# A change to a kernel

A Trainium2 kernel in Tile. Each change is traced through the code before it is run; then its result is given, and at the end why.

## The inputs

From the reference program:

~~~python
D_MODEL = 2048
BATCH = 1
SEQ = 512
DEPTH = 1
GRID_W = 64
MIX_DIM = D_MODEL
CONV_DIM = MIX_DIM // 2
NA_HEADS = 16
NA_HEAD_DIM = 64
NA_DIM = NA_HEADS * NA_HEAD_DIM
CONV_K = 31
WIN_H = 8
WIN_W = 16
IN_COLS = 2 * CONV_DIM + 3 * NA_DIM
D_FF = 5632
FFN_K = 3
EPS = 1e-6
kernel_name = "hybrid_conformer_conv_natten_convffn"
_drawn_inputs = setup_inputs
def setup_inputs(seed: int = 0) -> dict:
    key = jax.random.key(seed)
    ks = jax.random.split(key, 18)
    L = DEPTH
    def nrm(k, shape, scale):
        return jax.random.normal(k, shape, jnp.float32) * scale
    return {
        "x": nrm(ks[0], (BATCH, SEQ, D_MODEL), 1.0),
        "attn_norm_g": 1.0 + nrm(ks[1], (L, D_MODEL), 0.02),
        "w_in": nrm(ks[2], (L, D_MODEL, IN_COLS), D_MODEL ** -0.5),
        "conv_dw_w": nrm(ks[3], (L, CONV_K, CONV_DIM), CONV_K ** -0.5),
        "conv_dw_b": nrm(ks[4], (L, CONV_DIM), 0.02),
        "conv_ln_g": 1.0 + nrm(ks[5], (L, CONV_DIM), 0.02),
        "conv_ln_b": nrm(ks[6], (L, CONV_DIM), 0.02),
        "rpb": nrm(ks[7], (L, NA_HEADS, 2 * WIN_H - 1, 2 * WIN_W - 1), 0.1),
        "conv_out_g": 1.0 + nrm(ks[8], (L, CONV_DIM), 0.02),
        "na_out_g": 1.0 + nrm(ks[9], (L, NA_DIM), 0.02),
        "w_out": nrm(ks[10], (L, MIX_DIM, D_MODEL), MIX_DIM ** -0.5),
        "ffn_norm_g": 1.0 + nrm(ks[11], (L, D_MODEL), 0.02),
        "w_up": nrm(ks[12], (L, D_MODEL, 2 * D_FF), D_MODEL ** -0.5),
        "ffn_dw_w": nrm(ks[13], (L, FFN_K, 2 * D_FF), FFN_K ** -0.5),
        "ffn_dw_b": nrm(ks[14], (L, 2 * D_FF), 0.02),
        "w_down": nrm(ks[15], (L, D_FF, D_MODEL), D_FF ** -0.5),
        "final_norm_g": 1.0 + nrm(ks[16], (D_MODEL,), 0.02),
    }
def setup_inputs(seed=0):
    import zlib
    import numpy as np
    out = dict(_drawn_inputs(seed))
    spreads = {}
    factors = {'conv_dw_b': 2.711,
     'conv_ln_g': 4.234,
     'conv_ln_b': 4.912,
     'conv_out_g': 5.575,
     'na_out_g': 5.259,
     'ffn_norm_g': 5.03,
     'ffn_dw_b': 5.051,
     'final_norm_g': 2.902}
    for name, (base, spread) in spreads.items():
        noise = np.random.default_rng([zlib.crc32(name.encode()), seed]).standard_normal(out[name].shape)
        drawn = base * np.exp(spread * noise) if base else spread * noise
        out[name] = __import__('jax').numpy.asarray(drawn.astype(out[name].dtype))
    for name, factor in factors.items():
        out[name] = (out[name] * factor).astype(out[name].dtype)
    return out
~~~

## The kernel

This version passes the check below.

~~~python
from contextlib import ExitStack, contextmanager
import numpy as np
import concourse.bass as bass
import concourse.tile as tile
from concourse import mybir
from concourse.masks import make_identity
from concourse._compat import with_exitstack
F32 = mybir.dt.float32
F32R = mybir.dt.float32r
AF = mybir.ActivationFunctionType
ALU = mybir.AluOpType
AX = mybir.AxisListType
P = 128
D = 2048
S = 512
GW = 64
CONV = 1024
HEADS = 16
DH = 64
NA = 1024
CK = 31
WH = 8
WW = 16
FF = 5632
EPS = 1e-6
KD = D // P
NC_ = CONV // P
NP_ = HEADS // 2
NF = FF // P
U = 8
PAD = CK // 2
KW = 32
BLK = 16
NB = GW // BLK
KC0 = [0, 8, 24, 32]
H = S // 2
CH = 4
NCH = NF // CH
NT = 79
NR = 9
NEG = -1.0e30
ORDER = "aaaqqaqaaaqqaqqq"
NORM_AT = 5
PCOLS = [("g1", KD), ("dww", NC_ * CK), ("dwb", NC_), ("lng", NC_), ("lnb", NC_), ("cog", NC_),
         ("nag", NC_), ("g2", KD), ("fww", 2 * NF * 3), ("fwb", 2 * NF), ("g3", KD)]
POFF = {}
_o = 0
for _n, _w in PCOLS:
    POFF[_n] = _o
    _o += _w
NPAR = _o
@with_exitstack
def layer(ctx: ExitStack, tc: tile.TileContext, xT, w_in, w_out, w_up, w_down, par, tab, out):
    nc = tc.nc
    consts = ctx.enter_context(tc.tile_pool(name="consts", bufs=1))
    wpool = ctx.enter_context(tc.tile_pool(name="w", bufs=3))
    tp = ctx.enter_context(tc.tile_pool(name="t", bufs=NT))
    sm = ctx.enter_context(tc.tile_pool(name="sm", bufs=2))
    dram = ctx.enter_context(tc.tile_pool(name="dram", bufs=1, space=bass.MemoryType.DRAM))
    psm = ctx.enter_context(tc.tile_pool(name="psm", bufs=3, space=bass.MemoryType.PSUM))
    psa = ctx.enter_context(tc.tile_pool(name="psa", bufs=1, space=bass.MemoryType.PSUM))
    @contextmanager
    def shifted(by):
        at = tc.cur_priority
        tc.cur_priority = max(at + by, 0)
        yield
        tc.cur_priority = at + (tc.cur_priority - max(at + by, 0))
    def t2(name, dt=F32):
        return tp.tile([P, S], dt, tag="t2k", name=name)
    def t4(shape, name):
        return wpool.tile(shape, F32, tag="raw", name=name, bufs=NR)
    prm = consts.tile([P, NPAR], F32, name="prm")
    nc.sync.dma_start(prm, par)
    def pc(name, i):
        o = POFF[name] + i
        return prm[:, o:o + 1]
    ones = consts.tile([P, P], F32, name="ones")
    nc.vector.memset(ones, 1.0)
    ident = consts.tile([P, P], F32, name="ident")
    make_identity(nc, ident)
    def raw_unit(src, n):
        raw = t4([P, U * P], "raw")
        return raw, nc.sync.dma_start(raw[:, :n], src)
    def parts(raw, n):
        hi = wpool.tile([P, U * P], F32R, tag="whi", name="whi")
        lo = wpool.tile([P, U * P], F32R, tag="wlo", name="wlo")
        i = nc.scalar.activation(hi[:, :n], raw[:, :n], AF.Copy)
        j = nc.vector.tensor_sub(lo[:, :n], raw[:, :n], hi[:, :n].bitcast(F32))
        return hi, lo, i, j
    def unit(src, n):
        return parts(raw_unit(src, n)[0], n)[:2]
    def mm3(ps, w, wk, mh, ml, start, stop):
        hi, lo = w[:2]
        a = slice(wk * P, (wk + 1) * P)
        nc.tensor.matmul(ps, hi[:, a], mh, start=start, stop=False)
        nc.tensor.matmul(ps, hi[:, a], ml, start=False, stop=False)
        return nc.tensor.matmul(ps, lo[:, a], mh, start=False, stop=stop)
    steps = []
    def tick(behind):
        while steps:
            try:
                with tc.issue_after(behind.ins):
                    next(steps[0])
                return
            except StopIteration:
                steps.pop(0)
    def split(src, g, name):
        h, l = t2(name + "h", F32R), t2(name + "l", F32R)
        nc.scalar.activation(h, src, AF.Copy, scale=g)
        nc.vector.scalar_tensor_tensor(l, src, g, h.bitcast(F32), op0=ALU.mult, op1=ALU.subtract)
        return h, l
    def sum_sq(acc, src, first, to=slice(0, S)):
        if first:
            nc.scalar.activation(acc, src, AF.Square)
        else:
            q = t2("sq")[:, to]
            nc.scalar.activation(q, src, AF.Square)
            nc.vector.tensor_add(acc, acc, q)
    def rsqrt_steps(acc, n, name, to=slice(0, S), keep=True):
        m = (to.stop - to.start) // P
        ps = psa.tile([P, 2, S], F32, tag="sc", name="st")[:, 0]
        for i in range(m):
            nc.tensor.matmul(ps[:, i:i + 1], acc[:, to.start + i * P:to.start + (i + 1) * P], ones[:, 0:1],
                             start=True, stop=True)
        v, r, y = (sm.tile([P, S // P], F32, tag="rs" + c, name="rs" + c)[:, :m] for c in "vry")
        nc.vector.tensor_scalar(v, ps[:, :m], 1.0 / n, EPS, op0=ALU.mult, op1=ALU.add)
        nc.scalar.activation(r, v, AF.Sqrt)
        nc.vector.reciprocal(r, r)
        nc.vector.tensor_mul(y, v, r)
        nc.vector.tensor_mul(y, y, r)
        nc.vector.tensor_scalar(y, y, -0.5, 1.5, op0=ALU.mult, op1=ALU.add)
        nc.vector.tensor_mul(y, y, r)
        dg = t2("dg")
        for i in range(m):
            nc.vector.tensor_scalar(dg[:, i * P:(i + 1) * P], ident, y[:, i:i + 1], None, op0=ALU.mult)
        yield
        ps = psa.tile([P, 2, S], F32, tag="sc", name="st")[:, 0]
        nc.tensor.matmul(ps[:, :m * P], ones, dg[:, :m * P], start=True, stop=True)
        if not keep:
            return ps[:, :m * P]
        res = t2(name)
        nc.scalar.activation(res[:, to], ps[:, :m * P], AF.Copy)
        return res
    def rsqrt_of(*a, **k):
        g = rsqrt_steps(*a, **k)
        while True:
            try:
                next(g)
            except StopIteration as e:
                return e.value
    xs, x1, early = [], [], []
    acc1 = t2("acc1")
    pin = tc.keep_in_program_order
    first = [w_in[n, :, u * U * P:(u + 1) * U * P] for u in range(KD // U) for n in (NC_, 0)]
    for k in range(KD):
        x1.append(t2("x"))
        last = pin(nc.sync.dma_start(x1[k], xT[k]))
        h, l = t2("xh", F32R), t2("xl", F32R)
        pin(nc.scalar.activation(h, x1[k], AF.Copy, scale=pc("g1", k)))
        pin(nc.vector.scalar_tensor_tensor(l, x1[k], pc("g1", k), h.bitcast(F32), op0=ALU.mult, op1=ALU.subtract))
        xs.append((h, l))
        if k in (0, 2, 6, 15):
            raw, i = raw_unit(first[len(early)], U * P)
            pin(i)
            w = parts(raw, U * P)
            pin(w[2])
            pin(w[3])
            early.append(w[:2])
    early = [early[0], early[2], early[1], early[3]]
    rstd, late = [], []
    def stats1():
        for k in range(KD):
            sum_sq(acc1, x1[k], k == 0)
        for _ in range(3):
            yield
        rstd.append((yield from rsqrt_steps(acc1, D, "rstd1")))
    steps.append(stats1())
    def project(n):
        ps = psm.tile([P, S], F32, tag="mm", name="pj")
        for u in range(KD // U):
            w = early.pop(0) if early else unit(w_in[n, :, u * U * P:(u + 1) * U * P], U * P)
            for k in range(U):
                kk = u * U + k
                m = mm3(ps, w, k, xs[kk][0], xs[kk][1], kk == 0, kk == KD - 1)
            tick(m)
            while late:
                late.pop()()
        return ps
    ys, ypair = [], []
    def glu(i):
        pg, pv = project(NC_ + i), project(i)
        late.append(lambda: gated(i, pg, pv))
    def gated(i, pg, pv):
        g = t2("gate")
        nc.vector.tensor_mul(g, pg, rstd[0])
        nc.scalar.activation(g, g, AF.Sigmoid)
        nc.vector.tensor_mul(g, g, rstd[0])
        h = t2("ch")
        nc.vector.tensor_mul(h, pv, g)
        with shifted(600):
            if i % 2 == 0:
                ypair.append(t4([P, 2, S], "y"))
            y = ypair[-1][:, i % 2]
            o = POFF["dww"] + i * CK
            nc.vector.tensor_scalar(y, h, prm[:, o + PAD:o + PAD + 1], pc("dwb", i), op0=ALU.mult, op1=ALU.add)
            for j in range(CK):
                if j != PAD:
                    a, b = max(PAD - j, 0), S + min(PAD - j, 0)
                    nc.vector.scalar_tensor_tensor(y[:, a:b], h[:, a + j - PAD:b + j - PAD], prm[:, o + j:o + j + 1],
                                                   y[:, a:b], op0=ALU.mult, op1=ALU.add)
            ys.append(y)
    def group_a():
        acc = t2("acc")
        nc.vector.tensor_add(acc, ys[0], ys[1])
        for i in range(2, NC_):
            nc.vector.tensor_add(acc, acc, ys[i])
        ps = psa.tile([P, 2, S], F32, tag="sc", name="st")[:, 0]
        nc.tensor.matmul(ps, ones, acc, start=True, stop=True)
        mu = t2("mu")
        nc.vector.tensor_scalar(mu, ps, 1.0 / CONV, None, op0=ALU.mult)
        acc = t2("acc")
        for i in range(NC_):
            nc.vector.tensor_sub(ys[i], ys[i], mu)
            sum_sq(acc, ys[i], i == 0)
        r = rsqrt_of(acc, CONV, "rln")
        acc = t2("acc")
        for i in range(NC_):
            nc.vector.tensor_mul(ys[i], ys[i], r)
            nc.scalar.activation(ys[i], ys[i], AF.Silu, scale=pc("lng", i), bias=pc("lnb", i))
            sum_sq(acc, ys[i], i == 0)
        r = rsqrt_of(acc, CONV, "ra")
        for i in range(NC_):
            nc.vector.tensor_mul(ys[i], ys[i], r)
    aos = []
    acc_na = t2("accna")
    def grid(t, c0, w):
        return t.rearrange("p (r c) -> p r c", c=GW)[:, :, c0:c0 + w]
    def qkv(p):
        got = []
        for j, nm in enumerate("qkv"):
            ps = project(2 * NC_ + j * NP_ + p)
            if nm == "q":
                t = t2(nm)
                by = "p (r b c) -> p r b c"
                nc.vector.tensor_mul(t.rearrange("p (b r c) -> p r b c", b=NB, r=WH),
                                     ps.rearrange(by, b=NB, r=WH), rstd[0].rearrange(by, b=NB, r=WH))
            elif nm == "k":
                t = t2(nm)
                nc.vector.tensor_mul(t, ps, rstd[0])
            else:
                t = [t2("vw").rearrange("p (b k) -> p b k", b=2) for _ in range(NB // 2)]
                for b in range(NB):
                    nc.vector.tensor_mul(t[b // 2][:, b % 2].rearrange("p (r c) -> p r c", c=KW), grid(ps, KC0[b], KW),
                                         grid(rstd[0], KC0[b], KW))
            got.append(t)
        return got
    def attend(p, q, k, v):
        hps = [slice(j * DH, (j + 1) * DH) for j in range(2)]
        vt = []
        for half in range(2):
            ps = psa.tile([P, 4, P], F32, tag="tr", name="trv", bufs=2)
            for c in range(4):
                nc.tensor.transpose(ps[:, c, :], v[half][:, c // 2, c % 2 * P:(c % 2 + 1) * P], ident)
            t = t2("vt").rearrange("p (c k) -> p c k", c=4)
            nc.scalar.activation(t, ps, AF.Copy)
            vt.append(t)
        po = psa.tile([P, S], F32, tag="po", name="po")
        soft = []
        def scores(b0):
            both = psa.tile([P, 2, 2, 2 * P], F32, tag="sc", name="sc")
            for i in range(2):
                b = b0 + i
                for j, hp in enumerate(hps):
                    m = nc.tensor.matmul(both[:, j, i, :], q[hp, b * P:(b + 1) * P], grid(k, KC0[b], KW)[hp],
                                         start=True, stop=True)
                    if i or j:
                        pin(m)
            for j in range(2):
                tb = t2("tab").rearrange("p (i k) -> p i k", i=2)
                i = nc.sync.dma_start(tb, tab[2 * p + j][:, b0 // 2:b0 // 2 + 2])
                if p == 0:
                    pin(i)
                s = t2("s").rearrange("p (i k) -> p i k", i=2)
                nc.vector.scalar_tensor_tensor(s, both[:, j], DH ** -0.5, tb, op0=ALU.mult, op1=ALU.add)
                nm = sm.tile([P, 2], F32, tag="nm", name="nm")
                nc.vector.tensor_reduce(nm, s, axis=AX.X, op=ALU.max, negate=True)
                su = sm.tile([P, 2], F32, tag="su", name="su")
                for i in range(2):
                    nc.scalar.activation(s[:, i], s[:, i], AF.Exp, bias=nm[:, i:i + 1], accum_out=su[:, i:i + 1])
                nc.vector.reciprocal(su, su)
                for i in range(2):
                    nc.scalar.activation(s[:, i], s[:, i], AF.Copy, scale=su[:, i:i + 1])
                soft.append(s)
        pts = []
        def turn():
            pts.clear()
            for j in range(2):
                s = soft.pop(0)
                ps = psa.tile([P, 4, P], F32, tag="tr", name="trp", bufs=2)
                for i in range(2):
                    for ch in range(2):
                        m = nc.tensor.transpose(ps[:, 2 * i + ch, :], s[:, i, ch * P:(ch + 1) * P], ident)
                        if i or j or ch:
                            pin(m)
                pt = t2("pt").rearrange("p (c k) -> p c k", c=4)
                nc.scalar.activation(pt, ps, AF.Copy)
                pts.append(pt)
        def values(b0):
            for i in range(2):
                b = b0 + i
                for ch in range(2):
                    for j in (1, 0):
                        hp = hps[j]
                        m = nc.tensor.matmul(grid(po, b * BLK, BLK)[hp], vt[b // 2][:, 2 * (b % 2) + ch, hp],
                                             pts[j][:, 2 * i + ch, :], start=(ch == 0), stop=(ch == 1))
                        if (i, ch, j) != (0, 0, 1):
                            pin(m)
        yield
        scores(0)
        yield
        yield
        scores(2)
        turn()
        yield
        values(0)
        yield
        turn()
        yield
        values(2)
        ao = t2("ao")
        nc.scalar.activation(ao, po, AF.Copy)
        aos.append(ao)
        sum_sq(acc_na, ao, p == 0)
        yield
    p, n = -1, 0
    for step in ORDER:
        if step == "a":
            if n < 2:
                with tc.issue_after(last.ins):
                    glu(n)
            else:
                glu(n)
            n += 1
            continue
        p += 1
        steps.append(attend(p, *qkv(p)))
        if p == NORM_AT:
            with shifted(50):
                group_a()
    x2 = []
    for d in range(KD):
        xk = t2("x2")
        nc.sync.dma_start(xk, xT[d])
        x2.append(xk)
    def out_half(half, m, after=None):
        for d in range(KD):
            w = unit(w_out[half, d], U * P)
            ps = psm.tile([P, S], F32, tag="mm", name="po2")
            for k in range(U):
                i = mm3(ps, w, k, m[k][0], m[k][1], k == 0, k == U - 1)
            nc.vector.tensor_add(x2[d], x2[d], ps)
            tick(i)
            if after:
                after(d)
    ma = [split(ys[i], pc("cog", i), "ma") for i in range(NC_)]
    mb = []
    def norm_b():
        r = yield from rsqrt_steps(acc_na, NA, "rna")
        for i in range(NP_):
            nc.vector.tensor_mul(aos[i], aos[i], r)
            mb.append(split(aos[i], pc("nag", i), "mb"))
    steps.append(norm_b())
    out_half(0, ma)
    assert not steps
    acc2 = t2("acc2")
    xd = [dram.tile([P, S], F32, name=f"x2d{d}") for d in range(KD)]
    comb = [[] for _ in range(7)]
    def halves(src, c):
        t = t2("xc", F32R)
        nc.scalar.activation(t[:, :H], src, AF.Copy)
        nc.vector.tensor_sub(t[:, H:], src, t[:, :H].bitcast(F32))
        comb[c].append((t[:, :H], t[:, H:]))
    def after(d):
        nc.sync.dma_start(xd[d], x2[d])
        sum_sq(acc2, x2[d], d == 0)
        if d % 2 == 0:
            return
        b = []
        for i in (d - 1, d):
            t = t2("b")
            nc.scalar.activation(t, x2[i], AF.Copy, scale=pc("g2", i))
            b += [t[:, :H], t[:, H:]]
        b11, b12, b21, b22 = b
        t = t2("t")
        t1, t2_ = t[:, :H], t[:, H:]
        nc.vector.tensor_sub(t1, b11, b12)
        nc.vector.scalar_tensor_tensor(t2_, b22, -1.0, t1, op0=ALU.mult, op1=ALU.subtract)
        t = t2("t")
        t3, t4_ = t[:, :H], t[:, H:]
        nc.vector.tensor_sub(t3, b22, b12)
        nc.vector.scalar_tensor_tensor(t4_, t2_, -1.0, b21, op0=ALU.mult, op1=ALU.subtract)
        for c, f in enumerate((b11, t1, t2_, b21, t3, b22, t4_)):
            halves(f, c)
    out_half(1, mb, after)
    rstd2 = []
    def stats2():
        rstd2.append((yield from rsqrt_steps(acc2, D, "rstd2")))
    steps.append(stats2())
    def up(f):
        a11, a21, a22, a12 = (raw_unit(w_up[f, q], U * P)[0] for q in range(4))
        def product(c, w):
            w = parts(w, U * P)
            ps = (psa.tile([P, S], F32, tag="po", name="pu") if c == 6 else
                  psm.tile([P, S], F32, tag="mm", name="pu"))[:, :H]
            for k in range(U):
                m = mm3(ps, w, k, *comb[c][k], k == 0, k == U - 1)
            tick(m)
            return ps
        add = nc.vector.tensor_add
        uu, vv = t2("u"), t2("v")
        u, t, u2 = uu[:, :H], uu[:, H:], vv[:, :H]
        g, v = t2("g"), t2("vl")
        nc.scalar.activation(u, product(0, a11), AF.Copy)
        s_ = t4([P, U * P], "ws")
        add(s_, a21, a22)
        nc.scalar.activation(t, product(1, s_), AF.Copy)
        add(s_, s_, a11)
        add(u2, u, product(2, s_))
        add(t, t, u2)
        add(g[:, :H], u, product(3, a12))
        add(a21, a21, a11)
        ps = product(4, a21)
        add(u2, u2, ps)
        add(v[:, H:], t, ps)
        add(s_, s_, a12)
        add(g[:, H:], t, product(5, s_))
        add(v[:, :H], u2, product(6, a22))
        return g, v
    def conv3(a, n):
        y = t2("uy")
        o = POFF["fww"] + 3 * n
        nc.scalar.activation(y, a, AF.Identity, scale=prm[:, o + 1:o + 2], bias=pc("fwb", n))
        nc.vector.scalar_tensor_tensor(y[:, 1:], a[:, :S - 1], prm[:, o:o + 1], y[:, 1:], op0=ALU.mult, op1=ALU.add)
        nc.vector.scalar_tensor_tensor(y[:, :S - 1], a[:, 1:], prm[:, o + 2:o + 3], y[:, :S - 1],
                                       op0=ALU.mult, op1=ALU.add)
        return y
    def hidden(f):
        g, v = up(f)
        nc.vector.tensor_mul(g, g, rstd2[0])
        nc.vector.scalar_tensor_tensor(v, v, -1.0, rstd2[0], op0=ALU.mult, op1=ALU.mult)
        g, v = conv3(g, f), conv3(v, NF + f)
        nc.scalar.activation(g, g, AF.Silu)
        nc.vector.tensor_mul(g, g, v)
        return g
    def in_two(g):
        h, l = t2("hh", F32R), t2("hl", F32R)
        nc.scalar.activation(h, g, AF.Copy)
        nc.vector.tensor_sub(l, g, h.bitcast(F32))
        return h, l
    def down(f0, hs, ds):
        n = len(hs)
        for d0 in range(ds.start, ds.stop, U // n):
            w = unit(w_down[:, (f0 * KD + d0 * n) * P:(f0 * KD + d0 * n + U) * P], U * P)
            for d in range(d0, d0 + U // n):
                ps = psa.tile([P, S], F32, tag="tr", name="pd", bufs=2)
                for k in range(n):
                    mm3(ps, w, (d - d0) * n + k, *hs[k], k == 0, k == n - 1)
                t = t2("pdc")
                nc.scalar.activation(t, ps, AF.Copy)
                nc.gpsimd.dma_start(xd[d], t, accum_op=ALU.add)
    pend = None
    for c in range(NCH):
        hs = []
        for i in range(CH):
            hs.append(hidden(c * CH + i))
            at = [0, 4, 8, 12, 16] if c < NCH - 1 else [0, 0, 4, 8, 16]
            if pend is not None:
                down(*pend, slice(at[i], at[i + 1]))
        pend = (c * CH, [in_two(h) for h in hs])
    f0, hs = pend
    n = CH
    x2 = []
    for d in range(KD):
        xk = t2("x2")
        nc.sync.dma_start(xk, xd[d])
        x2.append(xk)
    ws = []
    for d0 in range(0, KD, 2):
        raw, _ = raw_unit(w_down[:, (f0 * KD + d0 * n) * P:(f0 * KD + (d0 + 2) * n) * P], 2 * n * P)
        for i in range(2):
            h, l = t2("dh", F32R), t2("dl", F32R)
            o = slice(i * n * P, (i + 1) * n * P)
            nc.scalar.activation(h, raw[:, o], AF.Copy)
            nc.vector.tensor_sub(l, raw[:, o], h.bitcast(F32))
            ws.append((h, l))
    def finish(d, r, to):
        nc.vector.scalar_tensor_tensor(x2[d][:, to], x2[d][:, to], pc("g3", d), r, op0=ALU.mult, op1=ALU.mult)
        nc.sync.dma_start(out[d, :, to], x2[d][:, to])
    done = None
    for t0 in range(0, S, S // 2):
        to = slice(t0, t0 + S // 2)
        acc3 = t2("acc3")
        for d in range(KD):
            ps = psm.tile([P, S], F32, tag="mm", name="pd")[:, to]
            for k in range(n):
                mm3(ps, ws[d], k, hs[k][0][:, to], hs[k][1][:, to], k == 0, k == n - 1)
            nc.vector.tensor_add(x2[d][:, to], x2[d][:, to], ps)
            sum_sq(acc3[:, to], x2[d][:, to], d == 0, to=to)
            if done is not None:
                finish(d, *done)
        done = (rsqrt_of(acc3, D, "rstd3", to=to, keep=False), to)
    for d in range(KD):
        finish(d, *done)
def _cols(a):
    return np.asarray(a).reshape(-1, P).T
def _units(w):
    k, n = w.shape
    return w.reshape(k // P, P, n // P, P).transpose(2, 1, 0, 3).reshape(n // P, P, k)
def kernel(**inputs):
    import concourse.bacc as bacc
    from concourse.bass_utils import run_bass_kernel_spmd
    a = {n: np.asarray(v) for n, v in inputs.items()}
    xT = np.ascontiguousarray(a["x"][0].T).reshape(KD, P, S)
    w_in = np.ascontiguousarray(_units(a["w_in"][0]))
    wo = a["w_out"][0]
    w_out = np.stack([_units(wo[:CONV]), _units(wo[CONV:])])
    w_up = _units(a["w_up"][0])
    wd = a["w_down"][0]
    w_down = np.concatenate([_units(wd[f * P:(f + CH) * P]).transpose(1, 0, 2).reshape(P, -1)
                             for f in range(0, NF, CH)], axis=1)
    wu = w_up.reshape(2, NF, P, KD // 2, 2, P).transpose(1, 0, 4, 2, 3, 5).reshape(NF, 4, P, U * P)
    w_up = np.ascontiguousarray(wu[:, [0, 2, 3, 1]])
    par = np.concatenate([
        _cols(a["attn_norm_g"][0]),
        a["conv_dw_w"][0].T.reshape(NC_, P, CK).transpose(1, 0, 2).reshape(P, -1),
        _cols(a["conv_dw_b"][0]), _cols(a["conv_ln_g"][0]), _cols(a["conv_ln_b"][0]),
        _cols(a["conv_out_g"][0]), _cols(a["na_out_g"][0]), _cols(a["ffn_norm_g"][0]),
        a["ffn_dw_w"][0].T.reshape(2 * NF, P, 3).transpose(1, 0, 2).reshape(P, -1),
        _cols(a["ffn_dw_b"][0]), _cols(a["final_norm_g"])], axis=1)
    rpb = a["rpb"][0]
    qr, qc = np.divmod(np.arange(P), BLK)
    kr, kc = np.divmod(np.arange(2 * P), KW)
    tab = np.full((HEADS, 3, P, 2 * P), NEG, rpb.dtype)
    for kind, b in ((0, 0), (1, 1), (2, 3)):
        c = b * BLK + qc[:, None]
        k = KC0[b] + kc[None, :]
        start = np.clip(c - WW // 2, 0, GW - WW)
        q_, k_ = np.nonzero((k >= start) & (k < start + WW))
        tab[:, kind, q_, k_] = rpb[:, kr[k_] - qr[q_] + WH - 1, (k - c)[q_, k_] + WW - 1]
    tab = np.ascontiguousarray(tab.transpose(0, 2, 1, 3))
    arrays = {"xT": xT, "w_in": w_in, "w_out": w_out, "w_up": w_up, "w_down": w_down,
              "par": np.ascontiguousarray(par), "tab": tab}
    nc = bacc.Bacc("TRN2", target_bir_lowering=False, num_devices=1, dynamic_dma_scratch_size=1024)
    args = [nc.dram_tensor(f"in_{n}", v.shape, mybir.dt.from_np(v.dtype), kind="ExternalInput").ap()
            for n, v in arrays.items()]
    out = nc.dram_tensor("out_T", (KD, P, S), F32, kind="ExternalOutput").ap()
    with tile.TileContext(nc) as tc:
        layer(tc, *args, out)
    r = run_bass_kernel_spmd(nc, [{f"in_{n}": v for n, v in arrays.items()}], core_ids=[0])
    return np.asarray(r.results[0]["out_T"]).reshape(D, S).T[None]
~~~

## The check

Each version is built for the chip and then run in the instruction-level simulator with its race detector on. The run must end, and the outputs must be finite and agree with the reference within bounds. A version can fail by a data race, a semaphore race, a deadlock, NaN or inf, wrong values, a read of memory that it has not written, or a refusal by the build. The simulator fills memory that was never written with NaN and refuses most reads of bytes that still belong to an earlier tile. Tile gives a tile its slot at its first write; tiles of one tag take their slots in the order in which the code first writes them, while other ready work may be reordered; a deadlock over slots is found when the kernel is built.

## Change 1, to the kernel above

~~~diff
--- before.py
+++ after.py
@@ -38,9 +38,11 @@
 NCH = NF // CH
 NT = 79
 NR = 9
+AHEAD = 2
 NEG = -1.0e30
 ORDER = "aaaqqaqaaaqqaqqq"
-NORM_AT = 5
+NORM_AT = 6
+RA_AFTER = 5
 PCOLS = [("g1", KD), ("dww", NC_ * CK), ("dwb", NC_), ("lng", NC_), ("lnb", NC_), ("cog", NC_),
          ("nag", NC_), ("g2", KD), ("fww", 2 * NF * 3), ("fwb", 2 * NF), ("g3", KD)]
 POFF = {}
@@ -95,15 +97,24 @@
         nc.tensor.matmul(ps, hi[:, a], mh, start=start, stop=False)
         nc.tensor.matmul(ps, hi[:, a], ml, start=False, stop=False)
         return nc.tensor.matmul(ps, lo[:, a], mh, start=False, stop=stop)
-    steps = []
+    steps, asteps = [], []
     def tick(behind):
-        while steps:
-            try:
-                with tc.issue_after(behind.ins):
-                    next(steps[0])
-                return
-            except StopIteration:
-                steps.pop(0)
+        for todo in (steps, asteps):
+            while todo:
+                try:
+                    with tc.issue_after(behind.ins):
+                        next(todo[0])
+                    break
+                except StopIteration:
+                    todo.pop(0)
+    plan, made = [], []
+    def weights():
+        at = weights.at
+        weights.at += 1
+        while len(made) < min(at + 1 + AHEAD, len(plan)):
+            made.append(plan[len(made)]())
+        return made[at]
+    weights.at = 0
     def split(src, g, name):
         h, l = t2(name + "h", F32R), t2(name + "l", F32R)
         nc.scalar.activation(h, src, AF.Copy, scale=g)
@@ -166,7 +177,18 @@
             pin(w[2])
             pin(w[3])
             early.append(w[:2])
-    early = [early[0], early[2], early[1], early[3]]
+    for i in (0, 2, 1, 3):
+        plan.append(lambda i=i: early[i])
+    a_, q_ = iter(range(NC_)), iter(range(NP_))
+    for step in ORDER:
+        i = next(a_ if step == "a" else q_)
+        for n in ((NC_ + i, i) if step == "a" else (2 * NC_ + j * NP_ + i for j in range(3))):
+            for u in range(KD // U):
+                plan.append(lambda n=n, u=u: unit(w_in[n, :, u * U * P:(u + 1) * U * P], U * P))
+    del plan[4:8]
+    for half in range(2):
+        for d in range(KD):
+            plan.append(lambda half=half, d=d: unit(w_out[half, d], U * P))
     rstd, late = [], []
     def stats1():
         for k in range(KD):
@@ -178,7 +200,7 @@
     def project(n):
         ps = psm.tile([P, S], F32, tag="mm", name="pj")
         for u in range(KD // U):
-            w = early.pop(0) if early else unit(w_in[n, :, u * U * P:(u + 1) * U * P], U * P)
+            w = weights()
             for k in range(U):
                 kk = u * U + k
                 m = mm3(ps, w, k, xs[kk][0], xs[kk][1], kk == 0, kk == KD - 1)
@@ -209,11 +231,13 @@
                     nc.vector.scalar_tensor_tensor(y[:, a:b], h[:, a + j - PAD:b + j - PAD], prm[:, o + j:o + j + 1],
                                                    y[:, a:b], op0=ALU.mult, op1=ALU.add)
             ys.append(y)
+    ma, ra = [], []
     def group_a():
         acc = t2("acc")
         nc.vector.tensor_add(acc, ys[0], ys[1])
         for i in range(2, NC_):
             nc.vector.tensor_add(acc, acc, ys[i])
+        yield
         ps = psa.tile([P, 2, S], F32, tag="sc", name="st")[:, 0]
         nc.tensor.matmul(ps, ones, acc, start=True, stop=True)
         mu = t2("mu")
@@ -222,15 +246,19 @@
         for i in range(NC_):
             nc.vector.tensor_sub(ys[i], ys[i], mu)
             sum_sq(acc, ys[i], i == 0)
-        r = rsqrt_of(acc, CONV, "rln")
+        yield
+        yield
+        r = yield from rsqrt_steps(acc, CONV, "rln")
         acc = t2("acc")
         for i in range(NC_):
             nc.vector.tensor_mul(ys[i], ys[i], r)
             nc.scalar.activation(ys[i], ys[i], AF.Silu, scale=pc("lng", i), bias=pc("lnb", i))
+            ma.append(split(ys[i], pc("cog", i), "ma"))
+        for i in range(NC_):
             sum_sq(acc, ys[i], i == 0)
-        r = rsqrt_of(acc, CONV, "ra")
-        for i in range(NC_):
-            nc.vector.tensor_mul(ys[i], ys[i], r)
+        for _ in range(RA_AFTER):
+            yield
+        ra.append((yield from rsqrt_steps(acc, CONV, "ra")))
     aos = []
     acc_na = t2("accna")
     def grid(t, c0, w):
@@ -345,33 +373,37 @@
         p += 1
         steps.append(attend(p, *qkv(p)))
         if p == NORM_AT:
-            with shifted(50):
-                group_a()
+            asteps.append(group_a())
     x2 = []
     for d in range(KD):
         xk = t2("x2")
         nc.sync.dma_start(xk, xT[d])
         x2.append(xk)
-    def out_half(half, m, after=None):
+    def out_half(m, read):
         for d in range(KD):
-            w = unit(w_out[half, d], U * P)
+            w = weights()
             ps = psm.tile([P, S], F32, tag="mm", name="po2")
             for k in range(U):
                 i = mm3(ps, w, k, m[k][0], m[k][1], k == 0, k == U - 1)
-            nc.vector.tensor_add(x2[d], x2[d], ps)
             tick(i)
-            if after:
-                after(d)
-    ma = [split(ys[i], pc("cog", i), "ma") for i in range(NC_)]
-    mb = []
+            read(d, ps)
+    mb, wait = [], []
     def norm_b():
         r = yield from rsqrt_steps(acc_na, NA, "rna")
         for i in range(NP_):
             nc.vector.tensor_mul(aos[i], aos[i], r)
             mb.append(split(aos[i], pc("nag", i), "mb"))
+    def read_a(d, ps):
+        wait.append((d, ps))
+        while ra and wait:
+            d, ps = wait.pop(0)
+            t = t2("oa")
+            nc.vector.tensor_mul(t, ps, ra[0])
+            nc.vector.tensor_add(x2[d], x2[d], t)
     steps.append(norm_b())
-    out_half(0, ma)
-    assert not steps
+    assert len(ma) == NC_
+    out_half(ma, read_a)
+    assert not steps and not asteps and not wait
     acc2 = t2("acc2")
     xd = [dram.tile([P, S], F32, name=f"x2d{d}") for d in range(KD)]
     comb = [[] for _ in range(7)]
@@ -380,7 +412,8 @@
         nc.scalar.activation(t[:, :H], src, AF.Copy)
         nc.vector.tensor_sub(t[:, H:], src, t[:, :H].bitcast(F32))
         comb[c].append((t[:, :H], t[:, H:]))
-    def after(d):
+    def after(d, ps):
+        nc.vector.tensor_add(x2[d], x2[d], ps)
         nc.sync.dma_start(xd[d], x2[d])
         sum_sq(acc2, x2[d], d == 0)
         if d % 2 == 0:
@@ -401,40 +434,60 @@
         nc.vector.scalar_tensor_tensor(t4_, t2_, -1.0, b21, op0=ALU.mult, op1=ALU.subtract)
         for c, f in enumerate((b11, t1, t2_, b21, t3, b22, t4_)):
             halves(f, c)
-    out_half(1, mb, after)
     rstd2 = []
     def stats2():
         rstd2.append((yield from rsqrt_steps(acc2, D, "rstd2")))
+    def factors(f):
+        def make(c):
+            if c == 0:
+                a[:] = [raw_unit(w_up[f, q], U * P)[0] for q in range(4)] + [t4([P, U * P], "ws")]
+            a11, a21, a22, a12, s_ = a
+            if c == 1:
+                add(s_, a21, a22)
+            elif c == 2:
+                add(s_, s_, a11)
+            elif c == 4:
+                add(a21, a21, a11)
+            elif c == 5:
+                add(s_, s_, a12)
+            return parts((a11, s_, s_, a12, a21, s_, a22)[c], U * P)[:2]
+        a = []
+        return [lambda c=c: make(c) for c in range(7)]
+    add = nc.vector.tensor_add
+    def down_units(c, i):
+        at = [0, 4, 8, 12, 16] if c < NCH - 1 else [0, 0, 4, 8, 16]
+        return range(at[i], at[i + 1], U // CH) if c else ()
+    def down_weights(f0, d0):
+        return w_down[:, (f0 * KD + d0 * CH) * P:(f0 * KD + d0 * CH + U) * P]
+    for c in range(NCH):
+        for i in range(CH):
+            plan.extend(factors(c * CH + i))
+            for d0 in down_units(c, i):
+                plan.append(lambda c=c, d0=d0: unit(down_weights((c - 1) * CH, d0), U * P))
+    out_half(mb, after)
     steps.append(stats2())
     def up(f):
-        a11, a21, a22, a12 = (raw_unit(w_up[f, q], U * P)[0] for q in range(4))
-        def product(c, w):
-            w = parts(w, U * P)
+        def product(c):
+            w = weights()
             ps = (psa.tile([P, S], F32, tag="po", name="pu") if c == 6 else
                   psm.tile([P, S], F32, tag="mm", name="pu"))[:, :H]
             for k in range(U):
                 m = mm3(ps, w, k, *comb[c][k], k == 0, k == U - 1)
             tick(m)
             return ps
-        add = nc.vector.tensor_add
         uu, vv = t2("u"), t2("v")
         u, t, u2 = uu[:, :H], uu[:, H:], vv[:, :H]
         g, v = t2("g"), t2("vl")
-        nc.scalar.activation(u, product(0, a11), AF.Copy)
-        s_ = t4([P, U * P], "ws")
-        add(s_, a21, a22)
-        nc.scalar.activation(t, product(1, s_), AF.Copy)
-        add(s_, s_, a11)
-        add(u2, u, product(2, s_))
+        nc.scalar.activation(u, product(0), AF.Copy)
+        nc.scalar.activation(t, product(1), AF.Copy)
+        add(u2, u, product(2))
         add(t, t, u2)
-        add(g[:, :H], u, product(3, a12))
-        add(a21, a21, a11)
-        ps = product(4, a21)
+        add(g[:, :H], u, product(3))
+        ps = product(4)
         add(u2, u2, ps)
         add(v[:, H:], t, ps)
-        add(s_, s_, a12)
-        add(g[:, H:], t, product(5, s_))
-        add(v[:, :H], u2, product(6, a22))
+        add(g[:, H:], t, product(5))
+        add(v[:, :H], u2, product(6))
         return g, v
     def conv3(a, n):
         y = t2("uy")
@@ -457,14 +510,13 @@
         nc.scalar.activation(h, g, AF.Copy)
         nc.vector.tensor_sub(l, g, h.bitcast(F32))
         return h, l
-    def down(f0, hs, ds):
-        n = len(hs)
-        for d0 in range(ds.start, ds.stop, U // n):
-            w = unit(w_down[:, (f0 * KD + d0 * n) * P:(f0 * KD + d0 * n + U) * P], U * P)
-            for d in range(d0, d0 + U // n):
+    def down(hs, ds):
+        for d0 in ds:
+            w = weights()
+            for d in range(d0, d0 + U // CH):
                 ps = psa.tile([P, S], F32, tag="tr", name="pd", bufs=2)
-                for k in range(n):
-                    mm3(ps, w, (d - d0) * n + k, *hs[k], k == 0, k == n - 1)
+                for k in range(CH):
+                    mm3(ps, w, (d - d0) * CH + k, *hs[k], k == 0, k == CH - 1)
                 t = t2("pdc")
                 nc.scalar.activation(t, ps, AF.Copy)
                 nc.gpsimd.dma_start(xd[d], t, accum_op=ALU.add)
@@ -473,11 +525,11 @@
         hs = []
         for i in range(CH):
             hs.append(hidden(c * CH + i))
-            at = [0, 4, 8, 12, 16] if c < NCH - 1 else [0, 0, 4, 8, 16]
-            if pend is not None:
-                down(*pend, slice(at[i], at[i + 1]))
-        pend = (c * CH, [in_two(h) for h in hs])
-    f0, hs = pend
+            if c == NCH - 1 and i == CH - 1:
+                hs = [in_two(h) for h in hs]
+            down(pend, down_units(c, i))
+        pend = hs if c == NCH - 1 else [in_two(h) for h in hs]
+    hs = pend
     n = CH
     x2 = []
     for d in range(KD):
@@ -486,7 +538,7 @@
         x2.append(xk)
     ws = []
     for d0 in range(0, KD, 2):
-        raw, _ = raw_unit(w_down[:, (f0 * KD + d0 * n) * P:(f0 * KD + (d0 + 2) * n) * P], 2 * n * P)
+        raw, _ = raw_unit(down_weights(NF - CH, d0), U * P)
         for i in range(2):
             h, l = t2("dh", F32R), t2("dl", F32R)
             o = slice(i * n * P, (i + 1) * n * P)
~~~

### Trace

1. The diff, hunk by hunk.
- Constants: `AHEAD = 2` is new, `NORM_AT` goes 5 to 6, `RA_AFTER = 5` is new.
- `tick` advances one generator of `steps` and one of `asteps`. `plan`, `made` and `weights()` prefetch units (tags `whi`, `wlo`, 3 slots; `raw`, 9 slots).
- The plan is filled with the early units, the `w_in` units and the `w_out` units, with `del plan[4:8]`. `project` calls `weights()`.
- `group_a` becomes a generator. It fills `ma` inside, sums squares, then yields `RA_AFTER` times before computing `ra`. `ys` is no longer multiplied by the last rstd.
- `out_half` takes `read`. `read_a` keeps PSUM tiles (pool `psm`, tag `mm`, 3 slots) in `wait` until `ra` exists.
- `after` takes over the add. `factors`, `down_units` and `down_weights` fill the plan; `up` and `down` use `weights()`; `in_two` moves ahead of the last `down`.

2. Does the plan order match consumption? `first` is (u0, NC_), (u0, 0), (u1, NC_), (u1, 0). The order `(0, 2, 1, 3)` gives both halves of project NC_, then both of project 0. `del plan[4:8]` removes exactly those two projects, 2 units each. `a_` and `q_` step through 8 a's and 8 q's as `ORDER` has them, and for q the three `2 * NC_ + j * NP_ + i` match `qkv`. Matches.

3. Do 3 `whi` slots suffice for a lookahead of 2? At call `at`, `made` reaches `at + 3` entries. Entry `at + 2` needs the slot of entry `at - 1`, whose matmuls are already emitted in the code. The first two projects use the four early units out of write order: the fourth is written at k = 15 and needs a slot of the first, whose matmuls need only `xs[0..7]`. At `at = 2` the fifth entry is written, and early[0] and early[2] have their matmuls behind them. No cycle.

4. Where does `group_a` stand when `out_half(ma, ...)` begins? The q's of "aaaqqaqaaaqqaqqq" are at indices 3, 4, 6, 10, 11, 13, 14, 15, so p = 6 is index 14 and p = 7 is index 15. `asteps.append(group_a())` runs after `qkv(6)`. Then `qkv(7)` runs three projects, and `tick(m)` sits inside `for u in range(KD // U)`, which is 2 trips. That is 6 ticks.
- Tick 1: adds of `ys`, first `yield`. The last a is index 12 and its `late` call runs in `qkv(5)`, so `ys` has all 8.
- Tick 2: mean matmul, `mu`, centring, squares, second `yield`.
- Tick 3: third `yield`.
- Tick 4: `rsqrt_steps` for "rln" up to its inner `yield`.
- Tick 5: "rln" finishes, Silu, 8 `split` calls into `ma`, squares, first of the `RA_AFTER` yields.
- Tick 6: second of those yields.
`assert len(ma) == NC_` therefore holds.

5. Do the 16 `ma` tiles of tick 5 run out of `t2k` slots? Tick 5 follows u = 0 of the last v project, which is the last reader of `xs[0..7]`. Those 16 tiles can be released by matmuls already issued before that point, and 16 more tiles are asked for. The full total of live tiles cannot be formed cheaply, but the release does not depend on the new tiles. Nothing found.

6. Is the deferred multiplication by `ra` right in value? The rstd of `ra` varies along the token axis, the same on all partitions, and the matmul contracts channels, so it may be applied to `ps` afterwards: `tensor_mul(t, ps, ra[0])`. One operand is in PSUM and `ra[0]`, returned with keep=True, is in SBUF, which VectorE allows. Correct arithmetic.

7. How many `mm` tiles does `wait` hold? `out_half` emits per d: `weights()`, `psm.tile`, 24 matmuls, `tick(i)`, `read(d, ps)`. Counting on from tick 6:
- d = 0: third `RA_AFTER` yield; `ra` empty, `wait` has 1.
- d = 1: fourth yield; `wait` has 2.
- d = 2: fifth yield; `wait` has 3.
- d = 3: the loop ends, `rsqrt_steps(acc, CONV, "ra")` runs to its inner `yield`; `wait` has 4.
- d = 4: the generator resumes, makes `res`, `ra.append` happens, StopIteration pops it; `read_a` now drains d = 0 to 4.
Five PSUM tiles would have to be live at once. The pool is `tc.tile_pool(name="psm", bufs=3, ...)`, and `name="po2"` shares tag `mm`.

8. Can the fourth tile be satisfied another way? The first matmul of d = 3 needs the slot of d = 0, 1 or 2. A tile is released only after all its accessors, and each of those three has `nc.vector.tensor_mul(t, ps, ra[0])` as accessor. That reads `ra[0]`, written by an activation from the broadcast matmul `nc.tensor.matmul(ps[:, :m * P], ones, dg[:, :m * P], ...)`.

Could that broadcast matmul be moved ahead of d = 3's? It is traced in the tick of d = 4 under `with tc.issue_after(behind.ins)`, where `behind` is the last matmul of d = 4. The edge binds TensorE instructions behind that matmul, so it cannot be hoisted. The partition-sum matmuls of "ra" are likewise tied behind d = 3's last matmul. The last matmul of d = 4 in turn comes after its tile's first write, which follows d = 3's in tag order.

The cycle: first write of d = 3 waits for the release of d = 0; the release waits for the multiply by `ra`; `ra` waits for a matmul behind d = 4; d = 4 waits for d = 3. No schedule breaks it.

9. Could the count be off by the other list? `tick` treats the two lists independently and breaks after one advance of each, so a backlog in `steps` neither delays nor speeds `asteps`. Only `RA_AFTER` sets the distance. A surplus of one tile would already suffice; the surplus here is two.

10. Remaining places, briefly. In `factors`, the next f's four raw tiles are asked for when c = 5 is consumed in chunk 0; by then c = 6 has been made, so every reader of the earlier five tiles is emitted: no second cycle. `down_units(0, i)` returns `()`, so `down(None, ())` does nothing. `in_two` before the last `down` only adds tiles. For the last chunk, `down_units` is consumed from the same lists as planned. `add` and `a` are bound before their closures run.

11. Weighing. The plan order, the lookahead and the arithmetic hold up. The held PSUM tiles do not: five are needed, three exist, and the edge from `issue_after` makes it certain on every schedule. A cycle over slots is met while the kernel is built, before any value is computed. The forecast is a deadlock found at build, over the slots of tag `mm` at the fourth tile of the first `out_half`.

Verdict before the run: it deadlocks (chance of passing: 3 in 100).

### Result

The version deadlocked.

~~~text
DeadlockException: Deadlock detected!
Tile po2_4220 (needed by I-4221, InstMatmult from kernel.py::97) is waiting for a slot of tag 'mm' of pool 'psm' (bufs=3); all of that tag's slots are held by po2_4085, po2_4130, po2_4174.
Tile whi_4296 (needed by I-4298, InstActivation from kernel.py::89) is waiting for a slot of tag 'whi' (without tag= or offset=, a tile's tag is its name) of pool 'w' (bufs=3); all of that tag's slots are held by whi_4126, whi_4170, whi_4216.
Tile raw_4758 (needed by I-4759, InstDMACopy from kernel.py::85) is waiting for a slot of tag 'raw' (without tag= or offset=, a tile's tag is its name) of pool 'w' (bufs=9); all of that tag's slots are held by raw_4294, raw_4344, raw_4421, raw_4463, raw_4511, raw_4558, raw_4612, raw_4690, raw_4724.
If the tiles on a line above must be live at the same time, raise bufs= for their tag or give some of them another tag.
  line 609, in kernel: with tile.TileContext(nc) as tc:
~~~

## Trying a fix

Step 7 finds the fault, and step 8 closes the cycle: po2_4085, po2_4130 and po2_4174 are d = 0 to 2, and po2_4220 is d = 3. `RA_AFTER = 5` must shrink until `ra` exists by d = 2; three `mm` banks then suffice.

~~~diff
--- before.py
+++ after.py
@@ -43,5 +43,5 @@
 ORDER = "aaaqqaqaaaqqaqqq"
 NORM_AT = 6
-RA_AFTER = 5
+RA_AFTER = 3
 PCOLS = [("g1", KD), ("dww", NC_ * CK), ("dwb", NC_), ("lng", NC_), ("lnb", NC_), ("cog", NC_),
          ("nag", NC_), ("g2", KD), ("fww", 2 * NF * 3), ("fwb", 2 * NF), ("g3", KD)]
~~~

The third yield now falls at d = 0, the partition sums at d = 1 and the broadcast at d = 2, whose `read_a` drains all three tiles before d = 3 asks for one. The fit is exact. The waits for `whi` and `raw` follow from the stalled matmuls. The main risk is a hidden fault in the later prefetch through `factors` or in the 79 slots of `t2k`, code the failed build never scheduled; recounting them shows no cycle. Chance of passing: 85 in 100.

The patched version passed the check.

The pass confirms that three held tiles fit and that the later prefetch builds; on a chip it was not run. It cures the fault, adds no order beyond that, and gives up two of the five delay yields, leaving no spare `mm` slot at d = 2. "`RA_AFTER = 5` must shrink" is too strong: `NORM_AT` sets the distance too, and `read_a` could copy each `ps` to SBUF if `t2k` has free slots.

## Why change 1 failed

A tile keeps its slot until its last accessor, so a value that this accessor needs must not wait on an instruction behind a later tile that can get no slot before that accessor has run. The rule comes from the message's demand for slots and the `issue_after` edges in the code. Before the change, `nc.vector.tensor_add(x2[d], x2[d], ps)` read each tile in its own iteration, and `ys` was already multiplied by `r`.

On a chip. The build stops while the instructions are being ordered, so no program exists and nothing reaches a chip.

The trace in hindsight. Steps 7 and 8 decided it, and their counts hold.

Step 9 is false in "Only `RA_AFTER` sets the distance". `NORM_AT` sets it too, since it fixes how many `project` ticks come before `out_half`.

Step 5 closed its slot question without a total of live `t2k` tiles. The message names no `t2k` tile, and the patched version leaves the `ma` splits on the same tick and built. Step 10's remaining places stand unchanged in the patched version, which settles them for the check.

To carry over. When a consumer holds tiles of one tag until a generator delivers a value, count the ticks left before the holding loop against the generator's yields, and compare the tiles held by then with the tag's `bufs`. Check as well whether `issue_after` ties the awaited instructions behind the loop's own matmuls.
